# Stick-breaking attention: full-height low-order score matmul, query-major output with sum of squares folded in, and the attention RMS statistic in the output mix

A Trainium2 kernel in Tile, reviewed for correctness before it was run.

## The reference

~~~python
import jax, jax.numpy as jnp
from jax import lax
import numpy as np
D_MODEL = 1024
BATCH = 1
SEQ = 1024
DEPTH = 1
N_META = 16
BLOCK = 128
ATTN_WIDTH = D_MODEL // 2
ATTN_HEADS = 8
ATTN_HEAD_DIM = ATTN_WIDTH // ATTN_HEADS
LRU_WIDTH = D_MODEL // 2
LRU_HEADS = 8
LRU_HEAD_DIM = LRU_WIDTH // LRU_HEADS
CONV_WIDTH = 4
LRU_C = 8.0
MIX_WIDTH = ATTN_WIDTH + LRU_WIDTH
IN_COLS = 3 * ATTN_WIDTH + 2 * LRU_WIDTH
PEER_HEADS = 8
PEER_KEY_DIM = 256
PEER_HALF = PEER_KEY_DIM // 2
N_KEYS = 128
N_EXPERTS = N_KEYS * N_KEYS
PEER_TOPK = 16
DEEPNORM_ALPHA = (2.0 * DEPTH) ** 0.25
DEEPNORM_BETA = (8.0 * DEPTH) ** -0.25
NORM_EPS = 1e-5
kernel_name = "hymba_sb_rglru_peer_deepnorm"
def layer_norm(x, g, b):
    xf = x.astype(jnp.float32)
    mu = jnp.mean(xf, axis=-1, keepdims=True)
    var = jnp.mean(jnp.square(xf - mu), axis=-1, keepdims=True)
    return ((xf - mu) * lax.rsqrt(var + NORM_EPS) * g.astype(jnp.float32) + b.astype(jnp.float32)).astype(x.dtype)
def rms_norm(x, g):
    xf = x.astype(jnp.float32)
    ms = jnp.mean(jnp.square(xf), axis=-1, keepdims=True)
    return (xf * lax.rsqrt(ms + NORM_EPS) * g.astype(jnp.float32)).astype(x.dtype)
def over_blocks(fn, *arrs):
    head = fn(*(a[:, :N_META] for a in arrs))
    n_blk = (arrs[0].shape[1] - N_META) // BLOCK
    def to_blocks(a):
        r = a[:, N_META:].reshape(a.shape[0], n_blk, BLOCK, *a.shape[2:])
        return jnp.moveaxis(r, 1, 0)
    body = lax.map(lambda blk: fn(*blk), tuple(to_blocks(a) for a in arrs))
    body = jnp.moveaxis(body, 0, 1)
    body = body.reshape(body.shape[0], n_blk * BLOCK, *body.shape[3:])
    return jnp.concatenate([head, body], axis=1)
def stick_breaking_block(q_blk, q_pos, k, v):
    z = jnp.einsum('bchd,bshd->bhcs', q_blk, k).astype(jnp.float32) * (ATTN_HEAD_DIM ** -0.5)
    k_pos = jnp.arange(k.shape[1], dtype=jnp.int32)
    mask = k_pos[None, :] < q_pos[:, None]
    log_beta = jax.nn.log_sigmoid(z)
    log_1m_beta = jnp.where(mask, jax.nn.log_sigmoid(-z), 0.0)
    suffix = lax.cumsum(log_1m_beta, axis=3, reverse=True) - log_1m_beta
    att = jnp.where(mask, jnp.exp(log_beta + suffix), 0.0)
    out = jnp.einsum('bhcs,bshd->bchd', att, v.astype(jnp.float32))
    return out.astype(q_blk.dtype)
def causal_depthwise_conv(x, w, b):
    y = lax.conv_general_dilated(
        x, w[:, None, :].astype(x.dtype), window_strides=(1,), padding=[(CONV_WIDTH - 1, 0)],
        dimension_numbers=('NWC', 'WIO', 'NWC'), feature_group_count=x.shape[-1])
    return y + b.astype(x.dtype)
def rg_lru(x, gate_a_w, gate_a_b, gate_x_w, gate_x_b, lam):
    bsz, t_len, ch = x.shape
    xh = x.reshape(bsz, t_len, LRU_HEADS, LRU_HEAD_DIM)
    r = jax.nn.sigmoid(jnp.einsum('bthi,hij->bthj', xh, gate_a_w).reshape(bsz, t_len, ch) + gate_a_b)
    i = jax.nn.sigmoid(jnp.einsum('bthi,hij->bthj', xh, gate_x_w).reshape(bsz, t_len, ch) + gate_x_b)
    log_a = -LRU_C * r.astype(jnp.float32) * jax.nn.softplus(-lam.astype(jnp.float32))
    a = jnp.exp(log_a)
    b_in = jnp.sqrt(-jnp.expm1(2.0 * log_a)) * (i * x).astype(jnp.float32)
    def combine(left, right):
        a1, b1 = left
        a2, b2 = right
        return a1 * a2, a2 * b1 + b2
    _, h = lax.associative_scan(combine, (a, b_in), axis=1)
    return h.astype(x.dtype)
def peer_block(xb, w_query, sub_keys, down, up):
    q = jnp.einsum('bcd,dhk->bchk', xb, w_query).astype(jnp.float32)
    q1, q2 = q[..., :PEER_HALF], q[..., PEER_HALF:]
    s1 = jnp.einsum('bchk,hnk->bchn', q1, sub_keys[:, 0].astype(jnp.float32))
    s2 = jnp.einsum('bchk,hnk->bchn', q2, sub_keys[:, 1].astype(jnp.float32))
    v1, i1 = lax.top_k(s1, PEER_TOPK)
    v2, i2 = lax.top_k(s2, PEER_TOPK)
    lead = v1.shape[:-1]
    cand = (v1[..., :, None] + v2[..., None, :]).reshape(*lead, PEER_TOPK * PEER_TOPK)
    cand_idx = (i1[..., :, None] * N_KEYS + i2[..., None, :]).reshape(*lead, PEER_TOPK * PEER_TOPK)
    sc, sel = lax.top_k(cand, PEER_TOPK)
    idx = jnp.take_along_axis(cand_idx, sel, axis=-1)
    g = jax.nn.softmax(sc, axis=-1)
    u_sel = down[idx]
    act = jax.nn.gelu(jnp.einsum('bchkd,bcd->bchk', u_sel, xb).astype(jnp.float32))
    w = (g * act).astype(xb.dtype)
    return jnp.einsum('bchk,bchkd->bcd', w, up[idx])
def setup_inputs(seed: int = 0) -> dict:
    key = jax.random.key(seed)
    ks = jax.random.split(key, 24)
    f32 = jnp.float32
    nrm = lambda k, shape, s: jax.random.normal(k, shape, f32) * s
    s_u = jax.random.uniform(ks[9], (DEPTH, LRU_WIDTH), f32, minval=0.9, maxval=0.999) ** (1.0 / LRU_C)
    return {
        "x": jax.random.normal(ks[0], (BATCH, SEQ, D_MODEL), f32),
        "meta_tokens": nrm(ks[1], (N_META, D_MODEL), 1.0),
        "ln_emb_g": 1.0 + nrm(ks[2], (D_MODEL,), 0.02),
        "ln_emb_b": nrm(ks[3], (D_MODEL,), 0.02),
        "w_in": nrm(ks[4], (DEPTH, D_MODEL, IN_COLS), D_MODEL ** -0.5),
        "conv_w": nrm(ks[5], (DEPTH, CONV_WIDTH, LRU_WIDTH), CONV_WIDTH ** -0.5),
        "conv_b": nrm(ks[6], (DEPTH, LRU_WIDTH), 0.01),
        "gate_a_w": nrm(ks[7], (DEPTH, LRU_HEADS, LRU_HEAD_DIM, LRU_HEAD_DIM), LRU_HEAD_DIM ** -0.5),
        "gate_a_b": nrm(ks[8], (DEPTH, LRU_WIDTH), 0.01),
        "gate_x_w": nrm(ks[10], (DEPTH, LRU_HEADS, LRU_HEAD_DIM, LRU_HEAD_DIM), LRU_HEAD_DIM ** -0.5),
        "gate_x_b": nrm(ks[11], (DEPTH, LRU_WIDTH), 0.01),
        "lru_lambda": jnp.log(s_u) - jnp.log1p(-s_u),
        "attn_norm_g": 1.0 + nrm(ks[12], (DEPTH, ATTN_WIDTH), 0.02),
        "lru_norm_g": 1.0 + nrm(ks[13], (DEPTH, LRU_WIDTH), 0.02),
        "w_out": nrm(ks[14], (DEPTH, MIX_WIDTH, D_MODEL), DEEPNORM_BETA * MIX_WIDTH ** -0.5),
        "ln1_g": 1.0 + nrm(ks[15], (DEPTH, D_MODEL), 0.02),
        "ln1_b": nrm(ks[16], (DEPTH, D_MODEL), 0.02),
        "peer_query_w": nrm(ks[17], (DEPTH, D_MODEL, PEER_HEADS, PEER_KEY_DIM), D_MODEL ** -0.5),
        "peer_sub_keys": nrm(ks[18], (DEPTH, PEER_HEADS, 2, N_KEYS, PEER_HALF), PEER_HALF ** -0.5),
        "peer_down": nrm(ks[19], (DEPTH, N_EXPERTS, D_MODEL), D_MODEL ** -0.5),
        "peer_up": nrm(ks[20], (DEPTH, N_EXPERTS, D_MODEL), DEEPNORM_BETA * PEER_HEADS ** -0.5),
        "ln2_g": 1.0 + nrm(ks[21], (DEPTH, D_MODEL), 0.02),
        "ln2_b": nrm(ks[22], (DEPTH, D_MODEL), 0.02),
    }
def reference(x, meta_tokens, ln_emb_g, ln_emb_b, w_in, conv_w, conv_b, gate_a_w, gate_a_b,
              gate_x_w, gate_x_b, lru_lambda, attn_norm_g, lru_norm_g, w_out, ln1_g, ln1_b,
              peer_query_w, peer_sub_keys, peer_down, peer_up, ln2_g, ln2_b):
    bsz = x.shape[0]
    meta = jnp.broadcast_to(meta_tokens[None].astype(x.dtype), (bsz, N_META, D_MODEL))
    h = layer_norm(jnp.concatenate([meta, x], axis=1), ln_emb_g, ln_emb_b)
    t_len = h.shape[1]
    pos = jnp.arange(t_len, dtype=jnp.int32)[None, :]
    splits = [ATTN_WIDTH, 2 * ATTN_WIDTH, 3 * ATTN_WIDTH, 3 * ATTN_WIDTH + LRU_WIDTH]
    for l in range(DEPTH):
        proj = h @ w_in[l].astype(h.dtype)
        q, k, v, xr, gr = jnp.split(proj, splits, axis=-1)
        q = q.reshape(bsz, t_len, ATTN_HEADS, ATTN_HEAD_DIM)
        k = k.reshape(bsz, t_len, ATTN_HEADS, ATTN_HEAD_DIM)
        v = v.reshape(bsz, t_len, ATTN_HEADS, ATTN_HEAD_DIM)
        attn = over_blocks(lambda qb, pb: stick_breaking_block(qb, pb[0], k, v), q, pos)
        attn = attn.reshape(bsz, t_len, ATTN_WIDTH)
        xr = causal_depthwise_conv(xr, conv_w[l], conv_b[l])
        lru = rg_lru(xr, gate_a_w[l], gate_a_b[l], gate_x_w[l], gate_x_b[l], lru_lambda[l]) * jax.nn.gelu(gr)
        mixed = jnp.concatenate([rms_norm(attn, attn_norm_g[l]), rms_norm(lru, lru_norm_g[l])], axis=-1)
        mixed = mixed @ w_out[l].astype(h.dtype)
        h = layer_norm(DEEPNORM_ALPHA * h + mixed, ln1_g[l], ln1_b[l])
        ffn = over_blocks(lambda xb: peer_block(xb, peer_query_w[l], peer_sub_keys[l], peer_down[l], peer_up[l]), h)
        h = layer_norm(DEEPNORM_ALPHA * h + ffn, ln2_g[l], ln2_b[l])
    return h[:, N_META:]
_first_inputs = setup_inputs
def setup_inputs(seed=0):
    import zlib
    import numpy as np
    out = dict(_first_inputs(seed))
    spreads = {}
    factors = {'gate_a_b': 26.438,
     'gate_x_b': 8.0,
     'attn_norm_g': 18.789,
     'lru_norm_g': 19.677,
     'ln2_g': 7.509,
     'ln2_b': 7.754}
    for name, (base, spread) in spreads.items():
        noise = np.random.default_rng([zlib.crc32(name.encode()), seed]).standard_normal(out[name].shape)
        drawn = base * np.exp(spread * noise) if base else spread * noise
        out[name] = __import__('jax').numpy.asarray(drawn.astype(out[name].dtype))
    for name, factor in factors.items():
        out[name] = (out[name] * factor).astype(out[name].dtype)
    return out
_narrow_inputs = setup_inputs
def setup_inputs(seed=0):
    out = dict(_narrow_inputs(seed))
    wider = {'attn_norm_g': 3.68, 'lru_norm_g': 3.69, 'ln2_g': 3.08, 'ln2_b': 3.08}
    for name, times in wider.items():
        mean = out[name].mean()
        out[name] = (mean + times * (out[name] - mean)).astype(out[name].dtype)
    return out
_drawn_inputs = setup_inputs
def setup_inputs(seed=0):
    import zlib
    import numpy as np
    out = dict(_drawn_inputs(seed))
    spreads = {}
    factors = {}
    for name, (base, spread) in spreads.items():
        noise = np.random.default_rng([zlib.crc32(name.encode()), seed]).standard_normal(out[name].shape)
        drawn = base * np.exp(spread * noise) if base else spread * noise
        out[name] = __import__('jax').numpy.asarray(drawn.astype(out[name].dtype))
    for name, factor in factors.items():
        out[name] = (out[name] * factor).astype(out[name].dtype)
    return out
~~~

## The kernel before

This version passed the check below.

Parts that the change does not touch are left out, as marked.

~~~python
from contextlib import ExitStack
import concourse.bass as bass
import concourse.tile as tile
from concourse import mybir
from concourse._compat import with_exitstack
from concourse.masks import make_identity
F32 = mybir.dt.float32
F32R = mybir.dt.float32r
BF16 = mybir.dt.bfloat16
I32 = mybir.dt.int32
U32 = mybir.dt.uint32
AF = mybir.ActivationFunctionType
ALU = mybir.AluOpType
AX = mybir.AxisListType
PSUM = bass.MemoryType.PSUM
DRAM = bass.MemoryType.DRAM
P = 128
NM = 16
S = 1024
T = NM + S
D = 1024
KC = D // P
NT = S // P
NB = NT + 1
AW = 512
H = 8
TOPK = 16
NSLOT = H * TOPK
NKEYS = 128
EPS = 1e-5
ALPHA = 2.0 ** 0.25
NEG = -1e30
LOWEST = -3.4e38
ST = 2
HY = 1
DT = NT - ST
DF = DT - HY
ND = DT * P
NF = DF * P
NS = ST * P
GB = 32
NGB = NF // GB
GI = 4
GLB = 2
GC = 4
LNB = ((0, 3), (3, 6), (6, 9))
KEEP = 2
KJ = DF - 1
DPB = 2
PINM = 1
UPB = 4
TRB = 3
PF = 5
HPF = 5
HGW = 1
OHX = 1
TXB = 2
RW = 1
GEB = 2
SPF = 0.95
AEW = 4
NCH = NKEYS
TCH = ((0, 272), (272, 656), (656, T))
XE = 2
RAQ = {i: 1 + (i > 7) for i in range(1, 16)}
RAG = (6, 7, 6, 6, 6)
RAM = {7: 2}
RA = sum(RAM.values()) + sum(RAQ.values()) + sum(RAG)
RAS = sorted([1 + 4 * i for i in range(min(RA, 32))] + [2 + 4 * i for i in range(RA - 32)])
@with_exitstack
def layer_kernel(ctx, tc, x, meta, vecs, chan, lnc, w_in, gate_w, w_out, wq, skT, down, downT, up, out, dbg=None):
    nc = tc.nc
    V, A, G, PE = nc.vector, nc.scalar, nc.gpsimd, nc.tensor
    SY = nc.sync
    dram = ctx.enter_context(tc.tile_pool(name="dram", bufs=1, space=DRAM))
    small = ctx.enter_context(tc.tile_pool(name="small", bufs=2))
    constx = ExitStack()
    const = constx.enter_context(tc.tile_pool(name="const", bufs=1, side="right"))
    ah_d = dram.tile([S, D], F32, name="ah_d")
    xh_d = dram.tile([S, D], F32, name="xh_d")
    al_d = dram.tile([KC, P, S], F32, name="al_d")
    ge_d = dram.tile([RA, P, NF], F32, name="ge_d")
    qx_d = dram.tile([16, P, NS], F32, name="qx_d")
    Gd = dram.tile([NCH // GI, P, NGB, GI * GB], F32, name="Gd")
    ones = const.tile([P, 1], F32, name="ones")
    G.memset(ones, 1.0)
    ch = const.tile([P, 4, 10], F32, name="ch")
    SY.dma_start(ch, chan)
    lc = const.tile([P, 4, KC], F32, name="lc")
    SY.dma_start(lc, lnc)
    rrl = const.tile([P, NT], F32, name="rrl")
    ident = const.tile([P, P], F32, name="ident")
    make_identity(nc, ident)
    def transpose(o, i):
        n = i.shape[0]
        PE.transpose(o, i, ident[:n, :n])
    def pin(i):
        tc.keep_in_program_order(i)
    class Pinned:
        def __getattr__(self, name):
            return lambda *a, **k: pin(getattr(V, name)(*a, **k))
    W = Pinned()
    def load_vec(pool, i, name):
        t = pool.tile([P, D], F32, name=name, tag=name)
        SY.dma_start(t, vecs[i].partition_broadcast(P))
        return t
    def split(hi, lo, src):
        A.activation(hi, src, AF.Copy)
        V.tensor_tensor(lo, src, hi.bitcast(F32), op=ALU.subtract)
    def mm3(o, lh, ll, rh, rl, start, stop, **kw):
        PE.matmul(o, ll, rh, start=start, stop=False, **kw)
        PE.matmul(o, lh, rh, start=False, stop=False, **kw)
        PE.matmul(o, lh, rl, start=False, stop=stop, **kw)
    def rsqrt_small(y, v, n, w, tag, small=small, V=V, mid=None):
        s = small.tile([P, w], F32, name=tag + "s", tag=tag + "s")
        t = small.tile([P, w], F32, name=tag + "t", tag=tag + "t")
# ... lines 117 to 124 left out
    def rsqrt_one(y, v, n):
        s = small.tile([P, 1], F32, name="lnrs1", tag="lnrs1")
        t = small.tile([P, 1], F32, name="lnrt1", tag="lnrt1")
# ... lines 128 to 130 left out
        V.tensor_scalar(t[:n], t[:n], -0.5, 1.5, op0=ALU.mult, op1=ALU.add)
        V.tensor_scalar(y, y, t[:n], None, op0=ALU.mult)
    def layer_norm(o, xt, n, g, b, geng, beng, parts=1, done=None):
        st = small.tile([P, 2, 6], F32, name="lnst", tag="lnst")
        mv = small.tile([P, 2], F32, name="lnmv", tag="lnmv")
        ve = small.tile([P, 1], F32, name="lnve", tag="lnve")
        rs = small.tile([P, 1], F32, name="lnrs", tag="lnrs")
        nm = small.tile([P, 1], F32, name="lnnm", tag="lnnm")
        for i in range(2):
            V.bn_stats(st[:n, i, :], xt[:n, i * 512:(i + 1) * 512])
        V.bn_aggr(mv[:n], st[:n])
        V.tensor_scalar(ve[:n], mv[:n, 1:2], EPS, None, op0=ALU.add)
        rsqrt_one(rs[:n], ve[:n], n)
        V.tensor_scalar(nm[:n], mv[:n, 0:1], rs[:n], -1.0, op0=ALU.mult, op1=ALU.mult)
        for i in range(parts):
            cs = slice(i * D // parts, (i + 1) * D // parts)
# ... lines 147 to 153 left out
    def transpose_split(hT, c0, src, n, pool, wk):
        for g4 in range(2):
            pt = pool.tile([P, 4, P], F32, name="tr")
# ... lines 157 to 159 left out
            tm = wk.tile([P, 4, P], F32, name="tm")
# ... lines 161 to 167 left out
    with ExitStack() as c1:
        hctx = ExitStack()
        hp = hctx.enter_context(tc.tile_pool(name="hp", bufs=1, side="right", reuse_waits="tile"))
        ap = c1.enter_context(tc.tile_pool(name="ap", bufs=1, reuse_waits="tile"))
        hT = [hp.tile([P, KC, T], F32R, name=f"hT{i}") for i in range(2)]
        wp = hctx.enter_context(tc.tile_pool(name="wp", bufs=2, side="right", reuse_waits="tile"))
        raws, slabs = {}, {}
        XR, GR = 3 * AW, 3 * AW + 512
# ... lines 176 to 179 left out
        def load_w(col):
            while col not in raws:
                c = raw_order.pop(0)
                raws[c] = wp.tile([P, KC, P], F32, name="wraw")
                SY.dma_start(raws[c], w_in[:, :, c:c + P])
            return raws.pop(col)
        def prep_slab():
            if slab_order:
                col = slab_order.pop(0)
                raw = load_w(col)
                wh = wp.tile([P, KC, P], F32R, name="wh")
                wl = wp.tile([P, KC, P], F32R, name="wl")
                split(wh, wl, raw)
                slabs[col] = (wh, wl)
        pps = c1.enter_context(tc.tile_pool(name="pps", bufs=2, space=PSUM, reuse_waits="tile"))
        xpx = ExitStack()
        xp = xpx.enter_context(tc.tile_pool(name="xp", bufs=2, side="right", reuse_waits="tile"))
        pre = set([XR] + slab_order[:-1])
        def pieces(col, use):
# ... lines 199 to 201 left out
            for a, b in TCH:
                ps = pps.tile([P, 512], F32, name="pp")
# ... lines 204 to 210 left out
        def conv_in(i):
            xr = xp.tile([P, 3 + T], F32, name="xr")
            G.memset(xr[:, :3], 0.0)
            return xr, pieces(XR + i * P, lambda a, b, ps: A.activation(xr[:, 3 + a:3 + b], ps, AF.Copy))
        with ExitStack() as c2:
            ga = c2.enter_context(tc.tile_pool(name="ga", bufs=1, reuse_waits="tile"))
            lw = c2.enter_context(tc.tile_pool(name="lw", bufs=3, reuse_waits="tile"))
            tps = c2.enter_context(tc.tile_pool(name="tps", bufs=4, space=PSUM, reuse_waits="tile"))
            mv9 = ga.tile([P, NT + 1, 2], F32, name="mv9")
            ve9 = ga.tile([P, NT + 1], F32, name="ve9")
            rs9 = ga.tile([P, NT + 1], F32, name="rs9")
            nm9 = ga.tile([P, NT + 1], F32, name="nm9")
            V.memset(mv9, 1.0)
            xts = []
            for j in range(NT + 1):
                n = NM if j == 0 else P
                xt = lw.tile([P, D], F32, name="xt", bufs=NT + 1)
# ... lines 228 to 230 left out
            def stats(j):
                n = NM if j == 0 else P
                st = small.tile([P, 2, 6], F32, name="lnst", tag="lnst")
# ... lines 234 to 247 left out
            for j0, j1 in LNB:
# ... lines 249 to 255 left out
                for c in range(KC):
                    pt = tps.tile([P, 512], F32, name="tr")
# ... lines 258 to 262 left out
                    tm = lw.tile([P, 3 * P], F32, name="tm")
# ... lines 264 to 272 left out
        with ExitStack() as c2:
            vt = ap.tile([P, NB, AW], F32, name="vt")
            with ExitStack() as c3:
                lr = c3.enter_context(tc.tile_pool(name="lr", bufs=1, reuse_waits="tile"))
                l2 = c3.enter_context(tc.tile_pool(name="l2", bufs=2, reuse_waits="tile"))
                gps = c3.enter_context(tc.tile_pool(name="gps", bufs=3, space=PSUM, reuse_waits="tile"))
                mps = c3.enter_context(tc.tile_pool(name="mps", bufs=1, space=PSUM, reuse_waits="tile"))
                sp8 = lr.tile([P, 4], F32, name="sp8")
                nsp8 = lr.tile([P, 4], F32, name="nsp8")
                t0 = lr.tile([P, 4], F32, name="t0")
                t1 = lr.tile([P, 4], F32, name="t1")
                t2 = lr.tile([P, 4], F32, name="t2")
                t3 = lr.tile([P, 4], F32, name="t3")
# ... lines 286 to 302 left out
                ys = [lr.tile([P, T], F32, name=f"y{i}") for i in range(4)]
                rs_ = [lr.tile([P, T], F32, name=f"r{i}") for i in range(4)]
                ts_ = [lr.tile([P, T], F32, name=f"t_{i}") for i in range(4)]
# ... lines 306 to 313 left out
                def lru_gates(i):
                    y = ys[i]
                    ig = l2.tile([P, T], F32, name="ig")
                    for gi, gt in ((0, rs_[i]), (1, ig)):
                        gw = l2.tile([P, P], F32, name=f"gw{gi}")
# ... lines 319 to 321 left out
                        for a, b in TCH:
                            ps = gps.tile([P, 512], F32, name="gp")
# ... lines 324 to 327 left out
                def values_w(half):
                    vh = [lr.tile([P, KC, 256], F32R, name=f"v{m}") for m in range(2)]
# ... lines 330 to 334 left out
                def values(half, vh):
                    for b in range(NB):
                        t0 = 0 if b == 0 else NM + (b - 1) * P
                        ps = pps.tile([P, 512], F32, name="pp")
                        for c in range(KC):
                            mm3(ps[:, :256], hT[0][:, c, t0:t0 + P], hT[1][:, c, t0:t0 + P], vh[0][:, c], vh[1][:, c], c == 0, c == KC - 1)
                        m = NM if b == 0 else P
                        A.activation(vt[:m, b, half * 256:half * 256 + 256], ps[:m, :256], AF.Copy)
                lru_in(0)
                softplus()
# ... lines 345 to 355 left out
                for i in range(4):
                    A.activation(rs_[i], rs_[i], AF.Exp, scale=nsp8[:, i:i + 1])
                for i in range(4):
                    sq = l2.tile([P, T], F32, name="ig")
                    V.tensor_tensor(sq, rs_[i], rs_[i], op=ALU.mult)
                    V.scalar_tensor_tensor(ts_[i], sq, 1.0, ts_[i], op0=ALU.add, op1=ALU.mult)
                    A.activation(ts_[i], ts_[i], AF.Sqrt)
                    V.tensor_tensor(ys[i], ys[i], ts_[i], op=ALU.mult)
                    V.tensor_tensor_scan(ts_[i], rs_[i], ys[i], 0.0, op0=ALU.mult, op1=ALU.add)
                ms = mps.tile([P, NT], F32, name="ms")
                ggs = []
                def lru_sum(i):
                    for j in range(NT):
                        PE.matmul(ms[:, j:j + 1], ggs[i][:, j * P:(j + 1) * P], ones,
                                  start=(i == 0 and j == 0), stop=(i == 3), skip_group_check=True)
                for i in range(4):
                    gg = l2.tile([P, T], F32, name="gg", bufs=2)
                    project(3 * AW + 512 + i * P, lambda a, b, ps: A.activation(gg[:, a:b], ps, AF.Gelu_apprx_tanh))
                    lo_ = ys[i][:, :S]
                    V.tensor_tensor(lo_, ts_[i][:, NM:], gg[:, NM:], op=ALU.mult)
                    SY.dma_start(al_d[4 + i], lo_)
                    A.activation(gg[:, :S], lo_, AF.Square)
                    ggs.append(gg)
                    if i > 0:
                        lru_sum(i - 1)
                lru_sum(3)
                mv = small.tile([P, NT], F32, name="msv")
                V.tensor_scalar(mv, ms, 1.0 / AW, EPS, op0=ALU.mult, op1=ALU.add)
                rsqrt_small(rrl, mv, P, NT, "rms")
            xpx.close()
            kp = c2.enter_context(tc.tile_pool(name="kp", bufs=2, reuse_waits="tile"))
            wk = c2.enter_context(tc.tile_pool(name="awk", bufs=2, reuse_waits="tile"))
            zps = c2.enter_context(tc.tile_pool(name="zps", bufs=2, space=PSUM, reuse_waits="tile"))
            trps = c2.enter_context(tc.tile_pool(name="trps0", bufs=2, space=PSUM, reuse_waits="tile"))
            pops = c2.enter_context(tc.tile_pool(name="pops", bufs=2, space=PSUM, reuse_waits="tile"))
            evn = [0]
            wch = {}
            identb = kp.tile([P, P], BF16, name="identb", bufs=1)
            V.tensor_copy(identb, ident)
            mask = kp.tile([P, P], BF16, name="mask", bufs=1)
            G.memset(mask, 0.0)
            G.affine_select(out=mask, in_=mask, compare_op=ALU.is_gt, fill=NEG, base=0, pattern=[[-1, P]], channel_multiplier=1)
            def load_wo(c, wr, mp):
                raw = wr.tile([P, D], F32, name="raw")
                SY.dma_start(raw, w_out[c * P:(c + 1) * P, :])
                wh = mp.tile([P, D], F32R, name=f"woh{c}")
                wl = mp.tile([P, D], F32R, name=f"wol{c}")
                gcol = ch[:, c % 4, 8 + c // 4:9 + c // 4]
                A.activation(wh, raw, AF.Copy, scale=gcol)
                V.scalar_tensor_tensor(wl, raw, gcol, wh.bitcast(F32), op0=ALU.mult, op1=ALU.subtract)
                wch[c] = (wh, wl)
            def att_a(u):
                p, j, KS, kl, QS = u
                ns = NM + P * (j + 1)
                nch = -(-ns // 512)
                step = -(-ns // (2 * nch)) * 2
                qs = slice(j * P, (j + 1) * P)
                bes = []
                for e in range(2):
                    rows = slice(64 * e, 64 * e + 64)
                    be = wk.tile([P, T], F32, name=f"be{e}")
                    om = wk.tile([P, T + 1], F32, name="om")
                    for a in range(0, ns, step):
                        b = min(ns, a + step)
                        z = zps.tile([P, 512], F32, name="z")
                        last = b == ns
                        PE.matmul(z[:, :b - a], QS[e][:, qs], KS[e][:, a:b], start=True, stop=False)
                        PE.matmul(z[:, :b - a], QS[e][rows, qs], kl[rows, a:b], start=False, stop=not last)
                        if last:
                            PE.matmul(z[:, b - a - P:b - a], identb, mask, start=False, stop=True)
                        A.activation(be[:, a:b], z[:, :b - a], AF.Sigmoid)
                        A.activation(om[:, a:b], z[:, :b - a], AF.Sigmoid, scale=-1.0)
                    G.memset(om[:, ns:ns + 1], 1.0)
                    rev = om[:, :ns][:, ::-1]
                    V.tensor_tensor_scan(rev, rev, rev, 1.0, op0=ALU.mult, op1=ALU.bypass)
                    V.tensor_tensor(be[:, :ns], be[:, :ns], om[:, 1:ns + 1], op=ALU.mult)
                    bes.append(be)
                return bes
            def att_b(u, bes):
                p, j, KS, kl, QS = u
                nb = j + 2
                po = pops.tile([P, P], F32, name="po")
                aTs = []
                for e in range(2):
                    be = bes[e]
                    aT = wk.tile([P, NB, P], F32, name=f"aT{e}")
                    for b0 in range(0, nb, 4):
                        f = min(nb - b0, 4)
                        pt = trps.tile([P, 4, P], F32, name="tr")
                        for i in range(f):
                            b = b0 + i
                            s0, m = (0, NM) if b == 0 else (NM + (b - 1) * P, P)
                            transpose(pt[:m, i, :], be[:, s0:s0 + m])
                        if b0 == 0:
                            A.activation(aT[:NM, 0], pt[:NM, 0], AF.Copy)
                        i0 = 1 if b0 == 0 else 0
                        if evn[0] % 3 == 2:
                            V.tensor_copy(aT[:, b0 + i0:b0 + f], pt[:, i0:f])
                        else:
                            A.activation(aT[:, b0 + i0:b0 + f], pt[:, i0:f], AF.Copy)
                        evn[0] += 1
                    aTs.append(aT)
                for b in range(nb):
                    m = NM if b == 0 else P
                    for e in range(2):
                        PE.matmul(po[64 * e:64 * e + 64], vt[:m, b, p * P + 64 * e:p * P + 64 * e + 64], aTs[e][:m, b], start=(b == 0), stop=(b == nb - 1))
                ao = wk.tile([P, P], F32, name="ao")
                A.activation(ao, po, AF.Copy)
                A.dma_start(al_d[p][:, j * P:(j + 1) * P], ao)
            def pair(p, res):
                kh = kp.tile([P, T], F32R, name="kh", bufs=1)
                kl = kp.tile([P, T], F32R, name="kl")
                qh = kp.tile([P, S], F32R, name="qh", bufs=1)
                ql = kp.tile([P, S], F32R, name="ql", bufs=1)
                KS = [kp.tile([P, T], F32R, name=f"KS{e}") for e in range(2)]
                QS = [kp.tile([P, S], F32R, name=f"QS{e}") for e in range(2)]
                yield from pieces(AW + p * P, lambda a, b, ps: split(kh[:, a:b], kl[:, a:b], ps))
                for e in range(2):
                    for d in range(2):
                        G.dma_start(KS[e][64 * d:64 * d + 64], kh[64 * e:64 * e + 64])
                def use(a, b, ps):
                    a2 = max(a, NM)
                    A.activation(qh[:, a2 - NM:b - NM], ps[:, a2 - a:], AF.Copy, scale=0.125)
                    V.scalar_tensor_tensor(ql[:, a2 - NM:b - NM], ps[:, a2 - a:], 0.125, qh[:, a2 - NM:b - NM].bitcast(F32), op0=ALU.mult, op1=ALU.subtract)
                yield from pieces(p * P, use)
                for e in range(2):
                    r, o = slice(64 * e, 64 * e + 64), slice(64 - 64 * e, 128 - 64 * e)
                    G.dma_start(QS[e][r], qh[r])
                    G.dma_start(QS[e][o], ql[r])
                res.append((KS, kl, QS))
            def mixed(c, j):
                ml = wr.tile([P, 4, P], F32R, name="ml")
                mh = wo.tile([P, 4, P], F32R, name="mh")
                al = ml.bitcast(F32)
                SY.dma_start(al, al_d[c:c + 4, :, j * P:(j + 1) * P].rearrange("c p t -> p c t"))
                if c == 0:
                    sq = wo.tile([P, 4, P], F32, name="sq", bufs=1)
                    A.activation(sq, al, AF.Square)
                split(mh, ml, al)
                return (mh, ml) if c else (mh, ml, sq)
            def lru_load(j):
                mh, ml = mixed(4, j)
                hr = wr.tile([P, D], F32, name="raw")
                SY.dma_start(hr, xh_d[j * P:(j + 1) * P, :])
                G.tensor_tensor(hr, hr, eg, op=ALU.mult)
                G.tensor_tensor(hr, hr, eb, op=ALU.add)
                return mh, ml, hr
            def lru_mix(j, mh, ml, hr):
                for hf in range(2):
                    cs = slice(hf * 512, hf * 512 + 512)
                    ps = pps.tile([P, 512], F32, name="pp")
                    for c in range(4):
                        wh, wl = wch[4 + c]
                        mm3(ps, mh[:, c], ml[:, c], wh[:, cs], wl[:, cs], c == 0, c == 3)
                    V.scalar_tensor_tensor(hr[:, cs], ps, rrl[:, j:j + 1], hr[:, cs], op0=ALU.mult, op1=ALU.add)
                SY.dma_start(ah_d[j * P:(j + 1) * P, :], hr)
            prev = None
            res = []
            for _ in pair(0, res):
                pass
            for p in range(4):
                cur = res.pop()
                gen = pair(p + 1, res) if p < 3 else iter(())
                for j in range(NT):
                    u = (p, j, *cur)
                    bes = att_a(u)
                    if prev is not None:
                        att_b(*prev)
                    prev = (u, bes)
                    next(gen, None)
                    if p == 2 and j == 6:
                        hctx.close()
                        wr = mixc.enter_context(tc.tile_pool(name="wr", bufs=2, side="right", reuse_waits="tile"))
                        wo = mixc.enter_context(tc.tile_pool(name="wo", bufs=2, side="right", reuse_waits="tile"))
                        mp = mixc.enter_context(tc.tile_pool(name="mp", bufs=1, side="right", reuse_waits="tile"))
                        mpa = mpx.enter_context(tc.tile_pool(name="mpa", bufs=1, side="right", reuse_waits="tile"))
                        eg = load_vec(mp, 0, "eg")
                        eb = load_vec(mp, 1, "eb")
                        A.activation(eg, eg, AF.Copy, scale=ALPHA)
                        A.activation(eb, eb, AF.Copy, scale=ALPHA)
                    if p == 2 and j >= 6:
                        for c in (4, 5) if j == 6 else (6, 7):
# ... lines 538 to 540 left out
                    if p == 3:
                        lcur = lnext
                        if j + 1 < NT:
                            lnext = lru_load(j + 1)
                        lru_mix(j, *lcur)
                        if 2 <= j < 6:
                            load_wo(j - 2, wr, mp)
            first = mixed(0, 0)
            att_b(*prev)
    main = ctx.enter_context(tc.tile_pool(name="main", bufs=1, reuse_waits="tile"))
    acc = main.tile([P, DT - 1, D], F32, name="acc")
    hk_d = dram.tile([P, D], F32, name="hk_d")
    h1s = main.tile([P, ST, D], F32, name="h1s")
    idx = main.tile([P, ST, NSLOT], I32, name="idx")
    gws = main.tile([P, ST, NSLOT], F32, name="gws")
    idh = main.tile([P, NSLOT], I32, name="idh")
    gwh = main.tile([P, NSLOT], F32, name="gwh")
    hTd = [main.tile([P, KC, NF], F32R, name=f"hTd{i}") for i in range(2)]
    def mix_out(h1, hTd, hTs):
        with mixc as c1:
            wm = c1.enter_context(tc.tile_pool(name="wm", bufs=2, side="right", reuse_waits="tile"))
            zps = c1.enter_context(tc.tile_pool(name="zps", bufs=3, space=PSUM, reuse_waits="tile"))
            trps = c1.enter_context(tc.tile_pool(name="trps", bufs=2, space=PSUM, reuse_waits="tile"))
            sps = c1.enter_context(tc.tile_pool(name="sps", bufs=1, space=PSUM, reuse_waits="tile"))
            def prep(j):
                mh, ml, sq = first if j == 0 else mixed(0, j)
                SY.dma_start(h1[j], ah_d[j * P:(j + 1) * P, :])
                mv = wm.tile([P, 1], F32, name="mva")
                rra = wm.tile([P, 1], F32, name="rra")
                ss = sps.tile([P, 1], F32, name="ss")
                for c in range(4):
                    PE.matmul(ss, sq[:, c], ones, start=(c == 0), stop=(c == 3))
                V.tensor_scalar(mv, ss, 1.0 / AW, EPS, op0=ALU.mult, op1=ALU.add)
                rsqrt_small(rra, mv, P, 1, "ra", wm)
                return mh, ml, rra
            def body(j, mh, ml, rra):
                for hf in range(2):
                    cs = slice(hf * 512, hf * 512 + 512)
                    ps = zps.tile([P, 512], F32, name="z")
                    for c in range(4):
                        wh, wl = wch[c]
                        mm3(ps, mh[:, c], ml[:, c], wh[:, cs], wl[:, cs], c == 0, c == 3)
                    V.scalar_tensor_tensor(h1[j][:, cs], ps, rra, h1[j][:, cs], op0=ALU.mult, op1=ALU.add)
                layer_norm(h1[j], h1[j], P, None, None, None, None)
            def tail(j):
                hT, jj = (hTd, j) if j < DF else (hTs, j - DF)
                transpose_split(hT, jj * P, h1[j], P, trps, wm)
                G.tensor_tensor(h1[j], h1[j], g1, op=ALU.mult)
                G.tensor_tensor(h1[j], h1[j], b1, op=ALU.add)
            nxt = prep(0)
            g1 = load_vec(mp, 2, "eg")
            b1 = load_vec(mp, 3, "eb")
            for j in range(NT):
                cur = nxt
                if j + 1 < NT:
                    nxt = prep(j + 1)
                body(j, *cur)
                for _ in range(RAM.get(j, 0)):
                    run_ahead()
                if j > 0:
                    tail(j - 1)
            tail(NT - 1)
    def topk_pools(c1, n, wb, side):
        tk = c1.enter_context(tc.tile_pool(name=f"tk{n}", bufs=1, side=side, reuse_waits="tile"))
        tkw = c1.enter_context(tc.tile_pool(name=f"tkw{n}", bufs=wb, side=side, reuse_waits="tile"))
        iotb = tk.tile([P, n, TOPK, TOPK], BF16, name=f"iotb{n}")
        G.iota(iotb, pattern=[[0, n], [1, TOPK], [0, TOPK]], base=0, channel_multiplier=0, allow_small_or_imprecise_dtypes=True)
        return tk, tkw, iotb
    def topk_scores(tkw, sps, sk, qsrc, n, sbb):
        sbs = []
        for j0 in range(0, n, 4):
            js = range(j0, min(n, j0 + 4))
            sc = sps.tile([P, 4, P], F32, name="sc")
            for j in js:
                PE.matmul(sc[:, j - j0], qsrc[:, j * P:(j + 1) * P], sk, start=True, stop=True)
            sb = tkw.tile([P, min(n, 4), P], F32, name="sb", bufs=sbb)
            A.activation(sb[:, :len(js)], sc[:, :len(js)], AF.Copy)
            sbs.append(sb)
        return sbs
    def topk1(W, tkw, sbs, n, v16, i16, between=None):
        for j in range(n):
# ... lines 622 to 624 left out
            s2 = tkw.tile([P, P], F32, name="s2")
# ... lines 626 to 630 left out
    def topk_cand(tkw, n, vv):
        cand = tkw.tile([P, n, 80], F32, name="cand", bufs=1)
# ... lines 633 to 639 left out
    def topk_pos(W, tkw, n, cand, tv):
        pos = tkw.tile([P, n, TOPK], U32, name="pos")
        for j in range(n):
            cf = cand[:, j]
            c2 = tkw.tile([P, 80], F32, name="c2")
# ... lines 645 to 649 left out
        rc = tkw.tile([P, 2, n, TOPK], U32, name="rc")
        W.tensor_scalar(rc[:, 0], pos, 3, None, op0=ALU.logical_shift_right)
        W.tensor_scalar(rc[:, 1], pos, 7, None, op0=ALU.bitwise_and)
        rf = tkw.tile([P, 2, n, TOPK], F32, name="rf")
        W.tensor_copy(rf, rc)
        ec = tkw.tile([P, n, TOPK], F32, name="ec")
        a0 = tkw.tile([P, n, TOPK], F32, name="a0")
        ab = tkw.tile([P, 2, n, TOPK], BF16, name="ab")
# ... lines 658 to 664 left out
    def topk_look(W, tkw, iotb, n, ab, ii, selo, G, ohb):
        ib = tkw.tile([P, 2, n, TOPK], BF16, name="ib")
        W.tensor_copy(ib, ii)
        for half in range(2):
            oh = tkw.tile([P, n, TOPK, TOPK], BF16, name="oh", bufs=ohb)
# ... lines 670 to 675 left out
    def queries(hTd, hTs, zps, sps, pool, tkw, iotb, tv, sel):
# ... lines 677 to 690 left out
        for h in range(H):
            vv = tkw.tile([P, 2, DT, TOPK], F32, name="vv")
            ii = tkw.tile([P, 2, DT, TOPK], U32, name="ii")
            sk = pool.tile([P, 2, P], F32, name="sk")
# ... lines 695 to 698 left out
            for half in range(2):
                hh = 2 * h + half
                wh, wl = slab.pop()
                qt = pool.tile([P, S], F32, name="qt")
                for hT, a, b, o in pieces:
                    ps = zps.tile([P, 512], F32, name="z")
# ... lines 705 to 726 left out
    def softmax(n, tv, gw, tkw):
        te = tkw.tile([P, H, n, TOPK], F32, name=f"te{n}", tag="te", bufs=1)
        sm = tkw.tile([P, H, n], F32, name=f"sm{n}", tag="sm", bufs=1)
# ... lines 730 to 734 left out
    tr = ctx.enter_context(tc.tile_pool(name="trw", bufs=TRB, reuse_waits="tile"))
    dn = ctx.enter_context(tc.tile_pool(name="dn", bufs=2, reuse_waits="tile"))
    pA = ExitStack()
    dps1 = pA.enter_context(tc.tile_pool(name="dps1", bufs=2, space=PSUM, reuse_waits="tile"))
    ddn = {}
    HN = NF // 2
    def load_slab(src):
        raw = tr.tile([P, KC, P], F32, name="raw")
        SY.dma_start(raw, src)
        hi = dn.tile([P, KC, P], F32R, name="dh")
        lo = dn.tile([P, KC, P], F32R, name="dl")
# ... lines 746 to 750 left out
    def down_gelu(c, dps, ge, tick=None):
        hi, lo = ddn.pop(c)
        for i in range(2):
            rs = slice(i * HN, (i + 1) * HN)
            ps = dps.tile([P, 512], F32, name="dps")
# ... lines 756 to 761 left out
    def run_ahead():
        c = next(ra)
        load_down(RAS[c])
        ge = geps[0].tile([P, NF], F32, name="ge")
# ... lines 766 to 769 left out
    selp = selctx.enter_context(tc.tile_pool(name="selp", bufs=1, reuse_waits="tile"))
    acck = selp.tile([P, D], F32, name="acck")
    h1 = [acck if i == KJ else acc[:, i - (i > KJ)] for i in range(DT)] + [h1s[:, i] for i in range(ST)]
    acch = h1[DF]
    selI = selp.tile([P, 2, DT, NSLOT], BF16, name="selI")
    gwd = selp.tile([P, DT, NSLOT], F32, name="gwd")
    ach = selp.tile([P, NSLOT], F32, name="ach")
    geps = [selctx.enter_context(tc.tile_pool(name="gep", bufs=GEB, reuse_waits="tile"))]
    hxc = ExitStack()
    hx = hxc.enter_context(tc.tile_pool(name="hx", bufs=1, reuse_waits="tile"))
    hTs = [hx.tile([P, KC, S - NF], F32R, name=f"hTs{i}") for i in range(2)]
# ... lines 781 to 783 left out
    if HY:
        rpx = ExitStack()
        rps.append(rpx.enter_context(tc.tile_pool(name="rp", bufs=HPF, side="right", reuse_waits="tile")))
    uu, ww, gg = {}, {}, {}
    def gather(src, ix):
        row = rps[-1].tile([P, D], F32, name="row")
# ... lines 790 to 819 left out
    with ExitStack() as c1:
        zps = c1.enter_context(tc.tile_pool(name="zps2", bufs=4, space=PSUM, reuse_waits="tile"))
        sps = c1.enter_context(tc.tile_pool(name="sps2", bufs=2, space=PSUM, reuse_waits="tile"))
        tk, tkw, iotb = topk_pools(c1, DT, 2, "left")
        tv = tk.tile([P, H, DT, TOPK], F32, name="tv")
        qp = c1.enter_context(tc.tile_pool(name="qp", bufs=2, reuse_waits="tile"))
# ... lines 826 to 830 left out
    with ExitStack() as c1:
        gb = c1.enter_context(tc.tile_pool(name="gb", bufs=2, reuse_waits="tile"))
        gt = c1.enter_context(tc.tile_pool(name="gt", bufs=2, reuse_waits="tile"))
        trps = c1.enter_context(tc.tile_pool(name="trps2", bufs=1, space=PSUM, reuse_waits="tile"))
        gps = c1.enter_context(tc.tile_pool(name="gps2", bufs=2, space=PSUM, reuse_waits="tile"))
        gc = c1.enter_context(tc.tile_pool(name="gc", bufs=1, reuse_waits="tile"))
        iof = gc.tile([P, NKEYS], F32, name="iof")
        G.iota(iof, pattern=[[1, NKEYS]], base=0, channel_multiplier=0, allow_small_or_imprecise_dtypes=True)
        scps = c1.enter_context(tc.tile_pool(name="scps", bufs=1, space=PSUM, reuse_waits="tile"))
        tkx, tkxw, iotx = topk_pools(c1, ST, TXB, "left")
        tvx = tkx.tile([P, H, ST, TOPK], F32, name="tvx")
        selx = tkx.tile([P, 2, ST, NSLOT], BF16, name="selx")
        def topk_x(h):
            vv = tkxw.tile([P, 2, ST, TOPK], F32, name="vv")
            ii = tkxw.tile([P, 2, ST, TOPK], U32, name="ii")
            sbs = []
            for half in range(2):
                sk = tkxw.tile([P, P], F32, name="sk")
                SY.dma_start(sk, skT[:, 2 * h + half])
                qx = tkxw.tile([P, NS], F32, name="qx")
# ... lines 851 to 881 left out
        iob = gc.tile([P, NKEYS, AEW], BF16, name="iob")
        G.iota(iob, pattern=[[1, NKEYS], [0, AEW]], base=0, channel_multiplier=0, allow_small_or_imprecise_dtypes=True)
        for j in range(DF):
            sf = gb.tile([P, 2, NSLOT], F32, name="sf")
            V.tensor_copy(sf, selI[:, :, j])
            pt = trps.tile([P, 3, P], F32, name="tr")
            for i, src in enumerate((sf[:, 0], sf[:, 1], gwd[:, j])):
                transpose(pt[:, i], src)
            sT = gb.tile([P, 3, P], F32, name="sT")
            A.activation(sT, pt, AF.Copy)
            sTb = gb.tile([P, P], BF16, name="sTb")
            V.tensor_copy(sTb, sT[:, 0])
            for t0 in range(0, P, GB):
                st = gb.tile([P, NKEYS // 2, GB, 2], F32, name="gst")
                for t8 in range(t0, t0 + GB, 8):
                    bt = gt.tile([P, 8, P], F32, name="bt")
                    at = gt.tile([P, 8, P], F32, name="at_")
                    V.tensor_tensor(bt, iof.unsqueeze(1).broadcast_to([P, 8, P]),
                                    sT[:, 1, t8:t8 + 8].unsqueeze(2).broadcast_to([P, 8, P]), op=ALU.is_equal)
                    for q0 in range(0, 8, AEW):
                        ae = gt.tile([P, NKEYS, AEW], BF16, name="ae")
# ... lines 903 to 906 left out
                    gpt = gps.tile([P, 8, P], F32, name="g")
# ... lines 908 to 923 left out
    with ExitStack() as c1:
        upp = c1.enter_context(tc.tile_pool(name="upp", bufs=4, side="right", reuse_waits="tile"))
        gex = c1.enter_context(tc.tile_pool(name="gex", bufs=1, side="right", reuse_waits="tile"))
        glp = c1.enter_context(tc.tile_pool(name="glp", bufs=GLB, side="right", reuse_waits="tile"))
        wpp = c1.enter_context(tc.tile_pool(name="wpp", bufs=GC + 2, reuse_waits="tile"))
        dps = c1.enter_context(tc.tile_pool(name="dps", bufs=DPB, space=PSUM, reuse_waits="tile"))
        ups = c1.enter_context(tc.tile_pool(name="ups", bufs=UPB, space=PSUM, reuse_waits="tile"))
        keep = c1.enter_context(tc.tile_pool(name="keep", bufs=1, space=PSUM))
        kept = {u: None for u in range(2 * DF - KEEP, 2 * DF)}
        gex0 = c1.enter_context(tc.tile_pool(name="gex0", bufs=1, reuse_waits="tile"))
        rps.append(c1.enter_context(tc.tile_pool(name="rp", bufs=PF, reuse_waits="tile")))
        def sparse_units():
            sp = c1.enter_context(tc.tile_pool(name="sp", bufs=1, reuse_waits="tile"))
# ... lines 937 to 945 left out
            for u, (j, s, k) in enumerate(units):
# ... lines 947 to 950 left out
                elif k == 0:
                    if s == 0:
                        act = sp.tile([P, NSLOT], F32, name="act")
# ... lines 954 to 972 left out
        def load_up(m, hf):
            raw = tr.tile([P, 2, 512], F32, name="raw")
            SY.dma_start(raw, up[2 * m * P:(2 * m + 2) * P, hf * 512:hf * 512 + 512].rearrange("(c p) d -> p c d", p=P))
            hi = upp.tile([P, 2, 512], F32R, name="uh")
            lo = upp.tile([P, 2, 512], F32R, name="ul")
# ... lines 978 to 980 left out
        def load_g(g, q):
            if g * GI < NCH:
                if q == 0:
                    gg[g] = glp.tile([P, NGB, GI // 2, GB, 2], F32, name="gl")
# ... lines 985 to 987 left out
        def down_a(c):
            ge = (gex0 if c in RAS else gex).tile([P, NF], F32, name="gex")
# ... lines 990 to 996 left out
        def down_chunk(c):
# ... lines 998 to 1001 left out
            wh = wpp.tile([P, NF], F32R, name="wh")
            wl = wpp.tile([P, NF], F32R, name="wl")
# ... lines 1004 to 1010 left out
        def final(j):
            o = rps[-1].tile([P, D], F32, name="row")
# ... lines 1013 to 1022 left out
        MP = NCH // 2
        def unit(j, hf, cs):
            u = 2 * j + hf
            hsl = slice(hf * 512, hf * 512 + 512)
            if u in kept:
                if cs[0] == 0:
                    kept[u] = keep.tile([P, 512], F32, name=f"keep{u}")
                ps = kept[u]
            else:
                ps = ups.tile([P, 512], F32, name="ups")
# ... lines 1033 to 1047 left out
        for m in range(MP):
# ... lines 1049 to 1052 left out
            if m == MP - 1:
# ... lines 1054 to 1056 left out
                h1[KJ] = rps[-1].tile([P, D], F32, name="row")
# ... lines 1058 to 1093 left out
def kernel(**inputs):
# ... lines 1095 to 1098 left out
    args = [nc.dram_tensor(k, v.shape, mybir.dt.from_np(v.dtype), kind="ExternalInput").ap() for k, v in arrays.items()]
    out = nc.dram_tensor("out", (S, D), F32, kind="ExternalOutput").ap()
# ... lines 1101 to 1105 left out
~~~

## The change

The change reshapes the attention matmuls so that they use the whole PE array. The low-order key correction contracts over all 128 partitions against a zero-padded copy of the query's high part. The value product writes query-major output, with queries on partitions.
That layout lets one VectorE multiply-reduce put each query's sum of squares into `ssq`. The block is transposed back before it is stored to `al_d`. The output mix then sums four numbers per row instead of squaring the reloaded block and running ones-matmuls, which frees the `sq` tile and one PSUM pool.

~~~diff
--- before.py
+++ after.py
@@ -88,8 +88,9 @@
     SY.dma_start(ch, chan)
     lc = const.tile([P, 4, KC], F32, name="lc")
     SY.dma_start(lc, lnc)
     rrl = const.tile([P, NT], F32, name="rrl")
+    ssq = const.tile([P, NT, 4], F32, name="ssq")
     ident = const.tile([P, P], F32, name="ident")
     make_identity(nc, ident)
     def transpose(o, i):
         n = i.shape[0]
@@ -392,8 +393,12 @@
             wch = {}
             identb = kp.tile([P, P], BF16, name="identb", bufs=1)
             V.tensor_copy(identb, ident)
             mask = kp.tile([P, P], BF16, name="mask", bufs=1)
+            qzs = [[kp.tile([P, P], F32R, name=f"qz{i}{e}", bufs=1) for e in range(2)] for i in range(2)]
+            for qz in qzs:
+                for e in range(2):
+                    V.tensor_scalar(qz[e], ident, 0.0, None, op0=ALU.mult)
             G.memset(mask, 0.0)
             G.affine_select(out=mask, in_=mask, compare_op=ALU.is_gt, fill=NEG, base=0, pattern=[[-1, P]], channel_multiplier=1)
             def load_wo(c, wr, mp):
                 raw = wr.tile([P, D], F32, name="raw")
@@ -410,18 +415,21 @@
                 nch = -(-ns // 512)
                 step = -(-ns // (2 * nch)) * 2
                 qs = slice(j * P, (j + 1) * P)
                 bes = []
+                qz = qzs[j % 2]
                 for e in range(2):
                     rows = slice(64 * e, 64 * e + 64)
+                    G.tensor_copy(qz[e][rows], QS[e][rows, qs])
+                for e in range(2):
                     be = wk.tile([P, T], F32, name=f"be{e}")
                     om = wk.tile([P, T + 1], F32, name="om")
                     for a in range(0, ns, step):
                         b = min(ns, a + step)
                         z = zps.tile([P, 512], F32, name="z")
                         last = b == ns
                         PE.matmul(z[:, :b - a], QS[e][:, qs], KS[e][:, a:b], start=True, stop=False)
-                        PE.matmul(z[:, :b - a], QS[e][rows, qs], kl[rows, a:b], start=False, stop=not last)
+                        PE.matmul(z[:, :b - a], qz[e], kl[:, a:b], start=False, stop=not last)
                         if last:
                             PE.matmul(z[:, b - a - P:b - a], identb, mask, start=False, stop=True)
                         A.activation(be[:, a:b], z[:, :b - a], AF.Sigmoid)
                         A.activation(om[:, a:b], z[:, :b - a], AF.Sigmoid, scale=-1.0)
@@ -454,15 +462,20 @@
                         else:
                             A.activation(aT[:, b0 + i0:b0 + f], pt[:, i0:f], AF.Copy)
                         evn[0] += 1
                     aTs.append(aT)
-                for b in range(nb):
-                    m = NM if b == 0 else P
-                    for e in range(2):
-                        PE.matmul(po[64 * e:64 * e + 64], vt[:m, b, p * P + 64 * e:p * P + 64 * e + 64], aTs[e][:m, b], start=(b == 0), stop=(b == nb - 1))
+                for e in range(2):
+                    for b in range(nb):
+                        m = NM if b == 0 else P
+                        PE.matmul(po[:, 64 * e:64 * e + 64], aTs[e][:m, b], vt[:m, b, p * P + 64 * e:p * P + 64 * e + 64], start=(b == 0), stop=(b == nb - 1))
                 ao = wk.tile([P, P], F32, name="ao")
                 A.activation(ao, po, AF.Copy)
-                A.dma_start(al_d[p][:, j * P:(j + 1) * P], ao)
+                pt = trps.tile([P, 4, P], F32, name="tr")
+                transpose(pt[:, 0], ao)
+                V.tensor_tensor_reduce(out=ao, in0=ao, in1=ao, scale=1.0, scalar=0.0, op0=ALU.mult, op1=ALU.add, accum_out=ssq[:, j, p:p + 1])
+                aoT = wk.tile([P, P], F32, name="aoT", bufs=1)
+                A.activation(aoT, pt[:, 0], AF.Copy)
+                SY.dma_start(al_d[p][:, j * P:(j + 1) * P], aoT)
             def pair(p, res):
                 kh = kp.tile([P, T], F32R, name="kh", bufs=1)
                 kl = kp.tile([P, T], F32R, name="kl")
                 qh = kp.tile([P, S], F32R, name="qh", bufs=1)
@@ -487,13 +500,10 @@
                 ml = wr.tile([P, 4, P], F32R, name="ml")
                 mh = wo.tile([P, 4, P], F32R, name="mh")
                 al = ml.bitcast(F32)
                 SY.dma_start(al, al_d[c:c + 4, :, j * P:(j + 1) * P].rearrange("c p t -> p c t"))
-                if c == 0:
-                    sq = wo.tile([P, 4, P], F32, name="sq", bufs=1)
-                    A.activation(sq, al, AF.Square)
                 split(mh, ml, al)
-                return (mh, ml) if c else (mh, ml, sq)
+                return mh, ml
             def lru_load(j):
                 mh, ml = mixed(4, j)
                 hr = wr.tile([P, D], F32, name="raw")
                 SY.dma_start(hr, xh_d[j * P:(j + 1) * P, :])
@@ -560,19 +570,16 @@
         with mixc as c1:
             wm = c1.enter_context(tc.tile_pool(name="wm", bufs=2, side="right", reuse_waits="tile"))
             zps = c1.enter_context(tc.tile_pool(name="zps", bufs=3, space=PSUM, reuse_waits="tile"))
             trps = c1.enter_context(tc.tile_pool(name="trps", bufs=2, space=PSUM, reuse_waits="tile"))
-            sps = c1.enter_context(tc.tile_pool(name="sps", bufs=1, space=PSUM, reuse_waits="tile"))
             def prep(j):
-                mh, ml, sq = first if j == 0 else mixed(0, j)
+                mh, ml = first if j == 0 else mixed(0, j)
                 SY.dma_start(h1[j], ah_d[j * P:(j + 1) * P, :])
                 mv = wm.tile([P, 1], F32, name="mva")
                 rra = wm.tile([P, 1], F32, name="rra")
-                ss = sps.tile([P, 1], F32, name="ss")
-                for c in range(4):
-                    PE.matmul(ss, sq[:, c], ones, start=(c == 0), stop=(c == 3))
-                V.tensor_scalar(mv, ss, 1.0 / AW, EPS, op0=ALU.mult, op1=ALU.add)
-                rsqrt_small(rra, mv, P, 1, "ra", wm)
+                V.tensor_reduce(mv, ssq[:, j], axis=AX.X, op=ALU.add)
+                V.tensor_scalar(mv, mv, 1.0 / AW, EPS, op0=ALU.mult, op1=ALU.add)
+                rsqrt_one(rra, mv, P)
                 return mh, ml, rra
             def body(j, mh, ml, rra):
                 for hf in range(2):
                     cs = slice(hf * 512, hf * 512 + 512)
~~~

## The check

The check is the build for the chip, then a run in the instruction-level simulator with its race detector on. The run must end, and the outputs must be finite and agree with the reference within bounds. The ways it can end:

A. it passes
B. a data race: two accesses to the same memory (SBUF, PSUM or DRAM) that nothing orders, a PSUM bank conflict among them
C. a semaphore race: a wait that different increments can meet, or an increment or clear that is not ordered with a wait and can change what the wait sees
D. deadlock or hang: instructions wait on each other for ever, whether the build finds the cycle, the simulator stops, or the run times out
E. NaN or inf turns up in an output or on the way
F. wrong values: finite, but they differ from the reference by more than the check allows
G. a read of memory that was never written or still holds another tile's data, or an access out of bounds
H. the build refuses the kernel: no space, an operand or instruction that the hardware rules do not allow, or a check of the builder such as low-precision accumulation
I. the chip stops the program with an error

## The review, before the run

**Low-order score term.** `QS[e][rows]` holds `qh` for head `e`, because `pair` writes `QS[e][r]` from `qh[r]` and puts `ql` in the other half. So `qz[e]` holds the high query in its own 64 rows and zeros elsewhere.
- The zeros come from `V.tensor_scalar(qz[e], ident, 0.0, ...)`. `ident` is finite, so no NaN enters. Later copies touch only `rows`, so the zero half survives every trip.
- `kl[:, a:b]` is written on all 128 partitions by `split` over `TCH`, which covers 0..T. The added products are exact zeros.
- Both operands stay F32R, and the copy moves values that are already rounded.

**Reuse of `qz`.** There are two sets, chosen by `j % 2`. NT is 8, so they also alternate across pairs. GpSimd rewrites a set two units after PE read it. These are ordinary tracked tiles, so the write-after-read wait is generated, as is the V-to-G-to-PE chain at the start.

**Value product.** `aTs[e][:m, b]` is [keys, queries] and `vt` is [keys, 64], so the output is [queries, 64] at columns `64*e`. Both heads now share one bank on all quadrants.
- The Trainium skill's PSUM page says a starting matmul clears the written bits of the whole bank on those quadrants, but not the data. Interleaved heads would therefore lose partial sums.
- The loop is now `for e` outside `for b`. Head 0 has stopped before head 1 starts, and same-bank writes stay in order. `topk_scores` already packs finished groups into one bank this way.

**Transpose back.** `transpose(pt[:, 0], ao)` gives [64e+d, query], the old layout of `al_d[p]`. Only `pt[:, 0]` is written and read. It takes one more turn of the two `tr` slots after this unit's `aT` transposes. Its producer chain (`po`, then `ao`) needs nothing later, so no slot cycle arises. The store moves to the SY queue after a tracked ACT write, and a single `aoT` buffer only serialises.

**In-place reduce.** `V.tensor_tensor_reduce(out=ao, ...)` overwrites `ao` after PE has read it, a tracked dependency. `accum_out=ssq[:, j, p:p+1]` covers all 8×4 entries over the loops, the last by the final `att_b(*prev)` before `mix_out`. `ssq` sits in `const`, which is still open because `tail` uses `ident`.

**RMS.** `mv` is the sum of four values, divided by 512, plus EPS. `rsqrt_one` receives [P, 1] operands of the kind `layer_norm` gives it, and its `small` tags already exist. `prep(j+1)` depends on nothing in `body(j)`, so two slots are enough.

**PSUM count.** Attention uses pps 2 + zps 2 + trps0 2 + pops 2 = 8 banks, unchanged. The mix drops to 3 + 2, plus `dps1` 2 = 7.

**SBUF space, which deserves the least trust.** Bytes per partition while `hp` and `wp` are still open:
- hT 66560, wp 24576, const about 990 including `ssq` 128.
- vt 18432.
- kp 54208 + 2048 for four `qz`.
- wk about 44480 + 512 for `aoT`.

That is about 211.8 kB, plus several hundred bytes of `small`. The Trainium skill's SBUF page gives about 208 KiB usable, which is 212992. It fits by a few hundred bytes; a second `aoT` buffer would take it to about the limit, so `bufs=1` matters.

After `hctx.close()`, the mix pools total about 90 kB against the 91 kB freed, helped by dropping `sq`. The extra 128 bytes of `ssq` also stay live in the later gate-building phase, which is tight and partly hidden. That is the residual risk.

**Numerics.** An F32 transpose through the identity preserves the values. The F32 value product only swaps operand roles, and the sum of squares changes only its summation order.

Chances: A 0.80, B 0.02, C 0.01, D 0.03, E 0.01, F 0.03, G 0.01, H 0.08, I 0.01.

Forecast: A

## The result

The version passed the check. It also gave the right result on a Trainium2 chip.

## Which parts matter

Each of these was run through the same check:

- the change without its part at lines 414 to 423 (from `for e in range(2):`) of the kernel before: passed the check
- the change without its part at lines 458 to 464 (from `for b in range(nb):`) of the kernel before: was refused by the build ("  line 1103, in kernel: with tile.TileContext(nc) as tc:")
- the change without its part at lines 564 to 574 (from `sps = c1.enter_context(tc.tile_pool(name="sps", bufs=1, space=PSUM, re`) of the kernel before: was refused by the build ("ValueError: not enough values to unpack (expected 3, got 2) /   line 1112, in kernel: layer_kernel(tc, *args, out) /   line 791, in layer_kernel: mix_out(h1, hTd, hTs)")

## Why

**Two heads in one PSUM bank.** Before the change the heads wrote `po[64 * e:64 * e + 64]`, which are different quadrants, so interleaving them was safe. Now both write `po[:, 64 * e:64 * e + 64]`, on all quadrants of one bank.

A starting matmul clears the written bits of the whole bank on those quadrants. The new order, `for e in range(2):` outside `for b in range(nb):`, ends head 0 before head 1 starts, and head 0's data stay in place.

With the old loop order and the new output, head 1's start at b = 0 would clear head 0's bits. Head 0's matmul at b = 1 would then overwrite its b = 0 result, so head 0 would lose the 16 meta keys. Not run.

**Zero padding.** `V.tensor_scalar(qz[e], ident, 0.0, None, op0=ALU.mult)` writes all 128 partitions once, and `G.tensor_copy(qz[e][rows], QS[e][rows, qs])` later rewrites only head `e`'s half. The other head's rows of `kl` are therefore multiplied by exact zero. Using `QS[e]` here would bring its `ql` half against the other head's `kl`. Not run.

The four names `qz{i}{e}` differ, so each tile has its own `bufs=1` slot. With the score part left out the version still passed, so the rest does not depend on it, and both forms meet the bounds.

**Layout and statistic.** The query-major `ao` is needed for a sum over the free dimension. `transpose(pt[:, 0], ao)` restores the old `al_d[p]` layout. `V.tensor_tensor_reduce(out=ao, ...)` comes after the transpose in code order, and the tile dependency makes it wait for PE's read.

`accum_out=ssq[:, j, p:p+1]` fills 4 × 8 columns over the units. The closing `att_b(*prev)` fills the last one before `mix_out` reads `ssq[:, j]`.

**The parts belong together.** Without the value-product part, the build was refused at `with tile.TileContext(nc) as tc:`. That variant still reads `ssq` in `prep` but nothing writes it. It adds no other tile and drops `aoT`, so lack of space is an unlikely reason. The line shown does not state the reason.

Without the `prep` part, unpacking fails because `mixed` now returns two values: "not enough values to unpack (expected 3, got 2)".

**Space.** The count while `hp` and `wp` are open is about 211.8 kB plus `small`, against about 212,800 bytes. When the mix pools replace `hp` and `wp`, 91136 bytes go and about 90112 come, giving about 210.8 kB. Keeping `sq` would add 2048 bytes and reach about 212.8 kB before `small`. By this count, removing `sq` pays for 2048 of the 2688 bytes that `qz`, `aoT` and `ssq` add. Not run, and some lines of these pools are left out above.

**PSUM banks.** Attention stays at 2 + 2 + 2 + 2 = 8. The mix has 3 + 2, plus 2 for `dps1`.

**Not settled.** The runs give no margin in bytes or in error. They do not show whether the change is faster, nor whether the old loop order would have exceeded the bounds.

## On a chip

This version also gave the right result on a Trainium2 chip, which agrees with the check. One ordering that a chip could expose is the `al_d` store and its reload, now both on the SY queue: the Trainium skill's page on DMA says a shared queue does not order them, so the order rests on the wait for the store's completion that the framework generates for the `al_d` tile.

## The review in hindsight

The forecast was right. The deciding step was the value product: the review saw that both heads now share one bank on all quadrants, applied the rule that a start clears the bits of the whole bank, and closed the doubt with the new loop order, "The loop is now `for e` outside `for b`."

Following `ssq` from `accum_out` over all 32 columns to `prep` was the second good step. The refused build without the value-product part fits its importance, since that variant leaves `ssq` unwritten.

The place named as least trusted, SBUF space, was counted with real numbers and held. One step was left short: "helped by dropping `sq`" does not give the total with `sq` kept. By the same count, keeping `sq` would have left almost nothing for the whole `small` pool, so its removal looks necessary rather than helpful.

## What to carry to other kernels

When a matmul output moves from separate partitions to separate columns of one PSUM bank, check the loop order again: a start clears the written bits of the whole bank on its quadrants, so an accumulation group still open there loses its partial sum at its next matmul. When a statistic moves to an earlier stage, check that every entry is written before its reader, and that producer, consumer and return values change together; two of the partial versions here were refused. When new tiles go into a nearly full SBUF, add up the bytes for each phase.
